# A change to a kernel

A Trainium2 kernel in raw Bass. Each change is traced through the code before it is run; then its result is given, and at the end why.

## The inputs

From the reference program:

~~~python
D_MODEL = 1024
BATCH = 1
SEQ = 256
DEPTH = 2
CHUNK = 64
HEAD_DIM = 64
ROPE_THETA = 10000.0
EPS = 1e-6
A_Q_HEADS = (D_MODEL // 2) // HEAD_DIM
A_KV_HEADS = A_Q_HEADS // 4
A_WINDOW = 128
A_PREV_CHUNKS = A_WINDOW // CHUNK
B_KEY_DIM = 128
B_VAL_DIM = 128
B_HEADS = (D_MODEL // 2) // B_VAL_DIM
B_BLOCK = 32
C_HEADS = D_MODEL // HEAD_DIM
C_PREV_CHUNKS = 8
REL_CLIP = 128
D_FF = 2816
CONV_WIDTH = 3
A_Q_DIM = A_Q_HEADS * HEAD_DIM
A_KV_DIM = A_KV_HEADS * HEAD_DIM
B_QK_DIM = B_HEADS * B_KEY_DIM
B_V_DIM = B_HEADS * B_VAL_DIM
EVEN_IN = A_Q_DIM + 2 * A_KV_DIM + 2 * B_QK_DIM + 2 * B_V_DIM
EVEN_MIX = A_Q_DIM + B_V_DIM
EVEN_SPLITS = (A_Q_DIM,
               A_Q_DIM + A_KV_DIM,
               A_Q_DIM + 2 * A_KV_DIM,
               A_Q_DIM + 2 * A_KV_DIM + B_QK_DIM,
               A_Q_DIM + 2 * A_KV_DIM + 2 * B_QK_DIM,
               A_Q_DIM + 2 * A_KV_DIM + 2 * B_QK_DIM + B_V_DIM)
C_DIM = C_HEADS * HEAD_DIM
ODD_IN = 3 * C_DIM
DEPTH_2 = 1
def setup_inputs(seed=0):
    out = dict(first_inputs(seed))
    for name, value in second_inputs(seed + 1).items():
        if name != "x":
            out[name + "_2"] = value
    return out
def setup_inputs(seed=0):
    import zlib
    import numpy as np
    out = dict(_drawn_inputs(seed))
    spreads = {}
    factors = {'even_sinks': 8.0,
     'hgrn_norm_w': 2.735,
     'ffn_conv_b': 3.299,
     'g_mix_2': 3.317,
     'b_forget_2': 40.728,
     'g_q_moba_2': 8.0,
     'g_k_moba_2': 8.0,
     'g_q_fox_2': 8.0,
     'g_k_fox_2': 8.0,
     'g_q_mem_2': 8.0,
     'g_k_mem_2': 8.0,
     'g_mem_2': 8.0,
     'g_ffn_2': 4.08}
    for name, (base, spread) in spreads.items():
        noise = np.random.default_rng([zlib.crc32(name.encode()), seed]).standard_normal(out[name].shape)
        drawn = base * np.exp(spread * noise) if base else spread * noise
        out[name] = jnp.asarray(drawn.astype(out[name].dtype))
    for name, factor in factors.items():
        out[name] = (out[name] * factor).astype(out[name].dtype)
    return out
~~~

## The kernel

This version passes the check below. Parts that the changes do not touch are left out, as marked.

~~~python
from contextlib import ExitStack
import numpy as np
import concourse.bass as bass
from concourse import mybir
F32 = mybir.dt.float32
F32R = mybir.dt.float32r
U32 = mybir.dt.uint32
ALU = mybir.AluOpType
ACT = mybir.ActivationFunctionType
AX = mybir.AxisListType
P = 128
S = 256
NT = S // P
D = 1024
KD = D // P
FF = 2816
KF = FF // P
HD = 64
EPS = 1e-6
# ... lines 20 to 46 left out
LEAD, TAIL, LEADS = 6, 7, 3
# ... lines 48 to 57 left out
        both, last_owner = [], -1
# ... lines 59 to 75 left out
TAILS = ["even_out", "down0", "odd_out", "down1", "merge_out", "down2"]
# ... lines 77 to 80 left out
def constants():
    f = np.float32
    tok = np.arange(S, dtype=f)[:, None]
# ... lines 84 to 157 left out
def build(nc, dram, out):
    with ExitStack() as ctx:
        def sb(name, shape, dt=F32, stack=ctx):
            return stack.enter_context(nc.sbuf_tensor(name, [P, *shape], dt))
        sems = {}
        def sem(name):
            sems[name] = ctx.enter_context(nc.semaphore(name))
            return sems[name]
# ... lines 166 to 171 left out
        y_hi, y_lo = y_both[:, 0], y_both[:, 1]
        gain = sb("gain", [2, D])
        xhat = sb("xhat", [NT, D])
# ... lines 175 to 179 left out
        pt = sb("pt", [2, 512])
        ident = sb("ident", [P])
# ... lines 182 to 193 left out
        ss = sb("ss", [2, 2, 2])
        ms = sb("ms", [2, 2])
# ... lines 196 to 206 left out
        first_gain = sb("first_gain", [KD])
# ... lines 208 to 251 left out
        ps = ctx.enter_context(nc.psum_tensor("ps", [P, 8, 512], F32))
# ... lines 253 to 258 left out
        def hi_at(n):
            return hi[:, AT[n][0]:AT[n][0] + UNIT]
        def lo_at(n):
# ... lines 262 to 267 left out
        ncum_kept = nc.dram_tensor("ncum_kept", (8, S), F32, kind="Internal").ap()
        ncum_rows = [ncum_low[:, i, :] for i in range(4)] + [ncum_high[:, i, :] for i in range(4)]
        fox_mask = qc[:, :, 0:384]
        qc_t = xhat[:, 0, :].rearrange("p (a b) -> p a b", a=4)
        m_sum = xhat[:, :, :].rearrange("p t n -> p (t n)").rearrange("p (k s) -> p k s", s=S)
        raw_in = [sem(f"raw_in{i}") for i in range(RAW)]
# ... lines 274 to 280 stand in the diff
        unit_used = sem("unit_used")
        tile_done = sem("tile_done")
        set_up = sem("set_up")
        scaled_ms, summed_ms, rooted = sem("scaled_ms"), sem("summed_ms"), sem("rooted")
        squared, weighed, normed, resid = sem("squared"), sem("weighed"), sem("normed"), sem("resid")
        turned, y_hi_done, y_lo_done = sem("turned"), sem("y_hi_done"), sem("y_lo_done")
# ... lines 287 to 331 left out
        def qk_place(j, f):
            if j == 0:
                return ps[:, 2 + f, 0:S]
            return ps[:, 6 + f, S * (j % 2):S * (j % 2) + S]
        def up_place(j, f):
            if j < LEADS:
                return ps[:, j, f * S:(f + 1) * S]
            return ps[:, (4 + 2 * (j - LEADS)) % 8 + f, :]
        def both_parts(j, i):
            b = (4 + 2 * (j - LEADS)) % 8
            return ps[:, b:b + 2, i * S:(i + 1) * S]
        def sums(layer, j):
            return (KF - LEADS) * layer + j + 1 - LEADS
        def lead_place(layer, j, t):
            b = (2 - 2 * t if layer == 1 else 2 * t) + j // 2
            return ps[:, b, (j % 2) * 256:(j % 2) * 256 + 256]
        def ahead(j):
            return 11 + j if j < 4 else 2 * j + 7
        def turns_before(stage):
            return 4 * stage - 4 * (stage > 5)
        def scaled_count(a):
# ... lines 353 to 358 stand in the diff
            return ps[:, b, :]
        def head_junk(i):
            return rot[:, :] if i < 2 else hv[:, i - 2, :] if i < 4 else whole(junk[i % 2])
        def two_banks(b):
            return ps[:, b:b + 2, :].rearrange("p a b -> p (a b)")
        def split4(ap):
            return ap.rearrange("p (a b) -> p a b", a=4)
        def token_half(y, kh, t):
            return y[:, 4 * kh:4 * kh + 4, t * P:(t + 1) * P]
        @block.sync
        def _(sp):
# ... lines 370 to 394 left out
            GAIN_AT = {FIRST["fill"] + 4: (2, 3), FIRST["up0"] + 10: (4, 5), FIRST["odd_qk"] + 4: (6, 7), FIRST["up1"] + 10: (8, 9),
                       FIRST["both_v"] + 6: (10,)}
            NCUM_AT = next(n for n in range(UNITS) if GIVER[n] >= FIRST["gates"] + 9)
            sp.dma_start(h[:, 0, 0:512], dram["x"][0:P, 0:512]).then_inc(x_half_in, 16)
            sp.dma_start(h[:, 0, 512:D], dram["x"][0:P, 512:D]).then_inc(x_in[0], 16)
            sp.dma_start(ident[:, :], dram["c_ident"]).then_inc(ident_in, 16)
# ... lines 401 to 407 stand in the diff
                    for t in range(NT):
                        sp.dma_start(mem_x[:, t, :], dram["mem"][t * P:(t + 1) * P, :]).then_inc(mem_in[t], 16)
                for g in GAIN_AT.get(n, ()):
                    gain_load(g)
                if n >= FEW:
# ... lines 413 to 433 left out
        def _(pool):
            pool.memset(half[:, :], -0.5).then_inc(set_up, 1)
            def root(*gains):
                for t in range(NT):
                    for g in gains:
# ... lines 439 to 445 stand in the diff
                        else:
                            pool.wait_ge(summed_ms, n - 4)
                        pool.tensor_tensor(rstd[:, g % 2, t:t + 1], ms[:, g % 2, t:t + 1], half[:, 0:1], ALU.pow).then_inc(rooted, 1)
            def head_roots(i, nh, d):
                pool.wait_ge(head_sum, i + 1)
                pool.tensor_scalar(hm[:, i % 2, :nh], hs[:, i % 2, :nh], 1.0 / d, EPS, ALU.mult, ALU.add).then_inc(head_ms, 1)
                pool.wait_ge(head_ms, i + 1)
                pool.tensor_tensor(hr[:, i % 2, :nh], hm[:, i % 2, :nh], half[:, :nh], ALU.pow).then_inc(head_root, 1)
            def low(layer):
                for j in range(KF):
                    if layer == 0 and j == 10:
                        for i in range(2, 4):
                            head_roots(i, 4, P)
                    pool.wait_ge(h_hi_done, KF * layer + j + 1)
                    pool.tensor_tensor(h_lo[:, j, :], pt[:, j % 2, :S], h_hi[:, j, :].bitcast(F32), ALU.subtract).then_inc(h_lo_done, 1)
# ... lines 461 to 467 stand in the diff
                for c in range(2):
                    cols = slice(512 * c, 512 * c + 512)
                    pool.tensor_tensor(xhat[:, t, cols], mem_x[:, t, cols], gain[:, 1, cols], ALU.mult).then_inc(weighed, 1)
            root(1)
            pool.wait_ge(exp_done, 2)
            pool.wait_ge(key_made, 1)
            pool.wait_ge(qf_evac, 4)
            pool.tensor_tensor(whole(hd), whole(hk), whole(hd), ALU.mult).then_inc(dec_done, 1)
            pool.tensor_tensor(whole(hq), whole(hq), whole(he), ALU.mult).then_inc(dec_done, 1)
            pool.wait_ge(const_in, 16 * 7)
            pool.wait_ge(hg_evac, 1)
            for t in range(NT):
                pool.tensor_tensor(hg[:, t, :], hg[:, t, :], hw[:, :], ALU.mult).then_inc(gated, 1)
# ... lines 481 to 504 left out
        def _(act):
            done = [0]
            def round_unit(n):
                w = WIDTH[n]
                act.wait_ge(raw_in[n % RAW], 16 * (n // RAW + 1))
                act.activation(hi_at(n)[:, :w], raw_at(n)[:, :w], ACT.Copy).then_inc(hi_done, 1)
            def units(upto):
                while done[0] < upto:
                    round_unit(done[0])
                    done[0] += 1
            def square(g, t, halves, waits):
                for i in range(2):
                    if g:
                        act.wait_ge(squared, 2 * norm_count(g, t) - 2)
                    act.wait_ge(*waits[i])
                    act.activation(junk[t][:, i, :], halves[i], ACT.Square, scale=D ** -0.5,
                                   accum_out=ss[:, g % 2, t, i:i + 1]).then_inc(squared, 1)
# ... lines 522 to 527 left out
            def turned_hi(stage, base, dst, tiles=(0, 1)):
                for t in tiles:
                    for kh in range(2):
                        act.wait_ge(turned, turns_before(stage) + 2 * t + kh + 1)
                        act.activation(token_half(dst, kh, t), split4(bank(base + 2 * t + kh)), ACT.Copy).then_inc(y_hi_done, 1)
# ... lines 533 to 564 left out
            def feed_forward(layer):
                up = FIRST[f"lead{layer}"]
                J0 = KF * layer
                def copy(j):
                    act.wait_ge(hmul, J0 + j + 1)
                    act.activation(h_hi[:, j, :], pt[:, j % 2, :S], ACT.Copy).then_inc(h_hi_done, 1)
                act.wait_ge(lead_made, 2 * layer + 1)
                act.activation(xhat[:, 0, 0:512], bank(2 if layer == 1 else 0), ACT.Copy).then_inc(lead_copied, 1)
                act.wait_ge(lead_made, 2 * layer + 2)
                act.activation(xhat[:, 0, 512:768], lead_place(layer, 2, 0), ACT.Copy).then_inc(lead_copied, 1)
                units(up + 10)
                act.wait_ge(unit_used, up + 4)
                act.activation(xhat[:, 1, 0:512], bank(0 if layer == 1 else 2), ACT.Copy).then_inc(lead_copied, 1)
                for j in range(KF):
                    if j < LEADS:
                        act.wait_ge(lead_turned, LEADS * layer + j + 1)
                    else:
                        act.wait_ge(unit_used, up + 2 * j + 2)
                        act.activation(pr[:, j % 2, :].rearrange("p (a b) -> p a b", a=2), both_parts(j, 1), ACT.Copy).then_inc(low_part, 1)
# ... lines 584 to 587 left out
                    if layer < 2:
                        act.activation(sc[:, j % 2, :S], g, ACT.Identity, scale=conv[:, layer, j, 2:3],
# ... lines 590 to 599 left out
                    if layer == 0 and j == 9:
                        for t in range(NT):
                            head_square(2 + t, mk[:, t, :].rearrange("p (a b) -> p a b", a=4), 4, P)
                copy(KF - 1)
                if layer == 0:
                    for t in range(NT):
# ... lines 606 to 623 stand in the diff
            units(FIRST["even_f"] + 2)
            for t in range(NT):
                act.wait_ge(rooted, norm_count(1, t))
                for c in range(2):
                    act.wait_ge(weighed, half_count(1, t, c))
                    cols = slice(512 * c, 512 * c + 512)
                    act.activation(xhat[:, t, cols], xhat[:, t, cols], ACT.Copy, scale=rstd[:, 1, t:t + 1]).then_inc(normed, 1)
# ... lines 631 to 633 left out
            for u in range(2):
                act.wait_ge(unit_used, FIRST["even_f"] + 2 * u + 2)
                act.activation(hf[:, 2 * u:2 * u + 2, :].rearrange("p a b -> p (a b)"), bank(u), ACT.Sigmoid).then_inc(qf_evac, 1)
# ... lines 637 to 640 left out
            act.activation(whole(hk), whole(hf), ACT.Copy, scale=-1.0, bias=1.0).then_inc(key_made, 1)
# ... lines 642 to 645 left out
            act.activation(hq[:, 0:2, :].rearrange("p a b -> p (a b)"), bank(2), ACT.Copy).then_inc(qf_evac, 1)
            act.wait_ge(cum_done, 1)
            act.activation(whole(he), whole(hc), ACT.Exp).then_inc(exp_done, 1)
            act.activation(whole(hd), whole(hc), ACT.Exp, scale=-1.0).then_inc(exp_done, 1)
# ... lines 650 to 653 left out
            act.activation(hq[:, 2:4, :].rearrange("p a b -> p (a b)"), bank(3), ACT.Copy).then_inc(qf_evac, 1)
            units(last("even_i"))
            for b in range(2):
                act.wait_ge(a_turned, b + 1)
                act.activation(q_t[:, :, b * P:(b + 1) * P], split4(bank(b)), ACT.Copy, scale=HD ** -0.5).then_inc(a_evac, 1)
            act.wait_ge(a_turned, 3)
            act.activation(k_t[:, :], ps[:, 6, :S], ACT.Copy).then_inc(a_evac, 1)
            units(FIRST["fill"] + 2)
            for t in range(NT):
                act.wait_ge(kend_turned, t + 1)
                act.activation(kend[:, t, :], bank(7 - t), ACT.Copy).then_inc(kend_evac, 1)
            def fill_copy(p):
                act.wait_ge(unit_used, FIRST["fill"] + 2 * p + 2)
                dst = (hg, mk, mv)[p // 2][:, :, 256 * (p % 2):256 * (p % 2) + 256]
                act.activation(dst, bank(6).rearrange("p (t c) -> p t c", t=NT), ACT.Copy).then_inc(fill_evac, 1)
            def even_hi(kh, t, i):
                act.wait_ge(turned, 4 * 2 + i)
                act.activation(token_half(y_hi, kh, t), split4(bank(EVEN_TURN[kh][t])), ACT.Copy).then_inc(y_hi_done, 1)
# ... lines 672 to 698 left out
            def out_hi(e):
                act.wait_ge(mixed, ATT["c"][0] + 4 * e + 4)
                act.activation(y2_hi[:, 2 * e:2 * e + 2, :], mixed_bank(2 * e), ACT.Copy).then_inc(y_hi_done, 1)
            units(last("odd_v") + 4)
            act.wait_ge(unit_used, last("odd_v"))
            act.activation(v1[:, 0, :], two_banks(4), ACT.Copy).then_inc(v_evac, 1)
            act.activation(warm[:, :], half[:, 8:16], ACT.Exp)
            for j in range(9):
                if j < 8:
                    act.wait_ge(unit_used, FIRST["odd_qk"] + 2 * j + 1)
                    act.activation(q1_t[:, j, :], qk_place(j, 0), ACT.Copy, scale=HD ** -0.5).then_inc(q_evac, 1)
# ... lines 710 to 726 left out
            act.activation(qkm[:, 0, :], two_banks(4), ACT.Copy).then_inc(m_evac, 1)
# ... lines 728 to 733 left out
            act.activation(v2[:, 0, :], two_banks(0), ACT.Copy).then_inc(v2_evac, 1)
            units(last("fox_qk") + 2)
            act.wait_ge(unit_used, last("fox_qk"))
            act.activation(qkf[:, 0, :], two_banks(4), ACT.Copy).then_inc(f_evac, 1)
# ... lines 738 to 744 left out
            for t in range(NT):
                act.activation(qc[:, t, :], bank(2 * t), ACT.Copy).then_inc(c_evac, 1)
# ... lines 747 to 751 left out
            def gate_copy(u):
                act.wait_ge(unit_used, FIRST["gates"] + 2 * u + 2)
                act.activation(gate[:, 2 * u:2 * u + 2, :].rearrange("p a b -> p (a b)"), bank(6 + u % 2), ACT.Copy).then_inc(gate_evac, 1)
            def heads_copy(first, n, dst, q_tiles, base):
                for b in range(n):
                    kh, t = b % 2, b // 2
                    act.wait_ge(heads_turned, first + b + 1)
                    act.activation(token_half(dst, kh, t), split4(bank(base + b)), ACT.Copy,
                                   scale=HD ** -0.5 if kh == 0 else 1.0).then_inc(heads_evac, 1)
            def branch_hi(i):
                act.wait_ge(mixed, (28, 32, 36, 40, 42, 44)[i])
                act.activation(branch_y(0, i // 2)[:, 2 * (i % 2):2 * (i % 2) + 2, :], mixed_bank(2 * i), ACT.Copy).then_inc(br_hi, 1)
# ... lines 764 to 768 left out
            for k in range(10):
# ... lines 770 to 772 left out
                if k == 0:
                    for t in range(NT):
                        act.wait_ge(heads_turned, 8 + t + 1)
                        act.activation(qc_t[:, :, t * P:(t + 1) * P], split4(bank(4 + t)), ACT.Copy, scale=P ** -0.5).then_inc(heads_evac, 1)
                if k == 1:
                    act.wait_ge(forget, 1)
                    act.activation(fz[:, 2, :], fz[:, 1, :], ACT.Exp, scale=-1.0).then_inc(forget_e, 1)
# ... lines 780 to 799 left out
            for c in range(2):
                act.wait_ge(br_sum, 2 + c + 1)
                act.activation(h_hi[:, 4 * c:4 * c + 4, :], m_sum[:, 4 * c:4 * c + 4, :], ACT.Copy).then_inc(merged_hi, 1)
# ... lines 803 to 812 left out
        def _(pe):
            def wait_unit(n):
                pe.wait_ge(lo_done, n + 1)
            def tokens_unit(name, n, t, base, y, splits, lo_last=False, y_lo_at=None):
                yh, yl = y
                k, tok = n - FIRST[name], slice(t * P, (t + 1) * P)
                for i, (x, w) in enumerate(((yh, hi_at), (yl, hi_at), (yh, lo_at)) if lo_last else ((yh, hi_at), (yh, lo_at), (yl, hi_at))):
                    if i == 2 and lo_last:
                        wait_unit(n)
                    if i == 2 and y_lo_at is not None:
                        pe.wait_ge(y_lo_done, y_lo_at)
# ... lines 824 to 834 left out
            def tokens_by(name, base, y, splits=((0, 512), (512, 512)), entry=None, stage=None, before_last=lambda: None, needs=None, turn_next=lambda: None):
                n0, n1 = FIRST[name], last(name)
                def part(n, t, **how):
                    return tokens_unit(name, n, t, base, y, splits, **how)
                def by_tile(first, count, leads, is_tail):
                    for n in range(first, first + count):
                        last_lead = leads and n == first + count - 1
                        if last_lead:
                            pe.wait_ge(hi_done, n + 1)
                        else:
                            wait_unit(n)
                        if needs is not None:
                            pe.wait_ge(*needs(n - n0))
                        if leads and n == n0 + 4:
                            pe.wait_ge(y_lo_done, 4 * stage + 2)
# ... lines 850 to 854 left out
                    for n in range(first, first + count):
                        y_at = 4 * stage + 3 + (n - n0) // 4 if leads and n - n0 in (0, 4) else None
                        if y_at:
                            pe.wait_ge(y_hi_done, y_at)
                        if is_tail and n == last(name) - 2:
                            turn_next()
                        if n == UNITS - 1:
                            last_unit(y)
# ... lines 863 to 869 stand in the diff
                    pe.wait_ge(y_lo_done, 4 * stage + 4)
                tail = n1 - TAIL if name in TAILS else n1
                while n < tail:
                    if n == n1 - 2:
                        before_last()
                    wait_unit(n)
                    if needs is not None:
                        pe.wait_ge(*needs(n - n0))
# ... lines 878 to 880 left out
                if name in TAILS:
                    by_tile(n, TAIL, False, True)
            def features_of(n, outs, y, nk=KD, cols=P, stage=None):
                pe.wait_ge(lo_done, n + 1)
                yh, yl = y
                for f, dst in enumerate(outs):
                    for k in range(nk):
                        if stage is not None and k % 4 == 0:
                            pe.wait_ge(y_lo_done, 4 * stage + 3 + k // 4)
                        at = slice(k * cols + f * P, k * cols + (f + 1) * P)
                        for w, x, first, final in ((hi_at, yh, True, False), (hi_at, yl, False, False), (lo_at, yh, False, True)):
                            mm = pe.matmul(dst, w(n)[:, at], x(k), start=first and k == 0, stop=final and k == nk - 1)
                return mm
            def features_pair(n, dst):
                pe.wait_ge(lo_done, n + 1)
# ... lines 896 to 902 left out
            def turn(stage, src, base, t, ready, count):
                for kh in range(2):
                    pe.wait_ge(ready, 2 * count - 1 + kh if ready is normed else count)
                    for kk in range(4):
                        mm = pe.transpose(ps[:, base + 2 * t + kh, kk * P:(kk + 1) * P],
                                          src[:, t, (4 * kh + kk) * P:(4 * kh + kk + 1) * P], ident[:, :])
                    mm.then_inc(turned, 1)
            def enter(stage, base, name, out_base, ready=normed, counts=None, y=None, turned_first=False, **more):
                counts = counts or [2 * NORM_OF_TURN[stage] + 1, 2 * NORM_OF_TURN[stage] + 2]
                if not turned_first:
                    turn(stage, xhat, base, 0, ready, counts[0])
                    warm_up(3)
                pe.wait_ge(y_lo_done, 4 * stage + 1)
                tokens_by(name, out_base, y or Y, entry=lambda t: turn(stage, xhat, base, t, ready, counts[1]), stage=stage, **more)
# ... lines 917 to 961 left out
            def mix(hh):
# ... lines 963 to 965 left out
                for t in range(NT):
                    for kt in range(t + 1):
                        mm = pe.matmul(place(hh, t), pt[:, hh % 2, i * P:(i + 1) * P], v(kt), start=kt == 0, stop=kt == t)
                        i += 1
                mm.then_inc(mixed, 1)
            def mix_pair(stage, p):
# ... lines 972 to 974 left out
                for kt in range(NT):
                    for i in range(2):
                        _, _, v = operands(stage, 2 * p + i)
                        mm = pe.matmul(dst[HD * i:HD * i + HD, kt * P:S], v(kt), pt[:, (a + i) % 2, S * kt:S * kt + (S, P)[kt]],
# ... lines 979 to 981 left out
            def mix_memory(hh):
# ... lines 983 to 985 left out
                for kt in range(NT):
                    mm = pe.matmul(mixed_bank(hh)[:, hh % 2, :], v(kt), pt[:, a % 2, S * kt:S * kt + S], start=kt == 0, stop=kt == 1)
                mm.then_inc(mixed, 1)
            Y = (y_hi, y_lo)
            def warm_up(n):
                for _ in range(n):
                    pe.matmul(ps[:, 7, 0:S], ones[:, 0:P], ones[:, :], start=True, stop=True)
# ... lines 993 to 999 stand in the diff
            for f in range(4):
                if f == 1:
                    pe.wait_ge(roped, 2)
                    for t in range(NT):
                        turn(1, xhat, 4, t, normed, 3 + t)
                n = FIRST["even_q"] + f
                features_of(n, [ps[:, 2 + f // 2, (f % 2) * S:(f % 2 + 1) * S]], of_tiles(Y)).then_inc(unit_used, 1)
            pe.wait_ge(qf_evac, 2)
            pe.wait_ge(y_lo_done, 8)
            for t in range(NT):
                turn_heads(qk, t, 0, t, a_turned)
            for t in range(NT):
                mm = pe.transpose(ps[:, 6, t * P:(t + 1) * P], qk[:, t, 512:640], ident[:, :])
            mm.then_inc(a_turned, 1)
            for n in range(FIRST["even_i"], last("even_i")):
                wait_unit(n)
                for t in range(NT):
                    for kk in range(2):
                        k = 2 * (n - FIRST["even_i"]) + kk
                        for x, w in ((y_hi, hi_at), (y_hi, lo_at), (y_lo, hi_at)):
                            mm = pe.matmul(ps[:, 4 + t, :], x[:, k, t * P:(t + 1) * P], w(n)[:, 512 * kk:512 * kk + 512],
                                           start=k == 0 and x is y_hi and w is hi_at, stop=k == KD - 1 and x is y_lo)
                mm.then_inc(unit_used, 1)
            def fill(first, a, b):
                for i, k in ((first + step // KD, step % KD) for step in range(a, b)):
# ... lines 1025 to 1055 left out
            def even_part(u, t):
                n, k, tok = FIRST["even_out"] + u, (u + 4) % 8, slice(t * P, (t + 1) * P)
# ... lines 1058 to 1073 left out
            for t in range(NT):
                tok = slice(t * P, (t + 1) * P)
# ... lines 1076 to 1106 left out
            pe.wait_ge(y_lo_done, 9)
# ... lines 1108 to 1116 left out
            pe.wait_ge(y_lo_done, 10)
            even_part(0, 1)
            pe.wait_ge(y_lo_done, 11)
# ... lines 1120 to 1122 left out
            pe.wait_ge(y_lo_done, 12)
# ... lines 1124 to 1127 left out
            def feed_forward(layer, stage, base, turn_next=lambda: None):
                up = FIRST[f"lead{layer}"]
                def lead(t):
                    tok = slice(t * P, (t + 1) * P)
                    for j in range(LEADS):
                        for half_ in range(2):
                            n = up + 2 * j + half_
                            last_lead = t == 0 and n == up + 2 * LEADS - 1
                            if last_lead:
                                pe.wait_ge(hi_done, n + 1)
# ... lines 1138 to 1140 left out
                            if j == 0:
                                pe.wait_ge(y_hi_done, 4 * stage + 2 * t + half_ + 1)
# ... lines 1143 to 1194 left out
            def out_part(k, t):
                n, tok = FIRST["odd_out"] + k, slice(t * P, (t + 1) * P)
# ... lines 1197 to 1315 left out
        def _(dve):
# ... lines 1317 to 1321 left out
            def units(upto):
                while done[0] < upto:
                    split_unit(done[0])
                    done[0] += 1
# ... lines 1326 to 1339 left out
            def norm(g, r, t, src):
                if r == 1:
                    dve.wait_ge(turned, 2 * t + 2)
                weigh(g, t, [src[:, t, 0:512], src[:, t, 512:D]])
                scale(g, t)
            def scale(g, t):
                dve.wait_ge(rooted, norm_count(g, t))
                for c in range(2):
                    dve.wait_ge(weighed, half_count(g, t, c))
                    cols = slice(512 * c, 512 * c + 512)
                    dve.tensor_scalar(xhat[:, t, cols], xhat[:, t, cols], rstd[:, g % 2, t:t + 1], None, ALU.mult).then_inc(normed, 1)
            def turned_lo(stage, base, dst, dst_hi, tiles=(0, 1)):
                for t in tiles:
                    for kh in range(2):
                        dve.wait_ge(y_hi_done, 4 * stage + 2 * t + kh + 1)
                        dve.tensor_tensor(token_half(dst, kh, t), split4(bank(base + 2 * t + kh)),
                                          token_half(dst_hi, kh, t).bitcast(F32), ALU.subtract).then_inc(y_lo_done, 1)
            def mean_square(g, t):
                dve.wait_ge(squared, 2 * norm_count(g, t))
                dve.tensor_scalar(ms[:, g % 2, t:t + 1], ss[:, g % 2, t, 0:1], ss[:, g % 2, t, 1:2], EPS, ALU.add, ALU.add).then_inc(summed_ms, 1)
            def weigh_product(g, t, base, *ready):
                weigh(g, t, [bank(base[t]), bank(base[t] + 1)], (1, 0), [ready, (squared, 2 * norm_count(g, t) - 1)])
            def add_product(g, p, t):
# ... lines 1363 to 1365 left out
                for c in range(2):
                    cols = slice(512 * c, 512 * c + 512)
                    dve.scalar_tensor_tensor(h[:, t, cols], xhat[:, t, cols], rstd[:, g % 2, t:t + 1], h[:, t, cols],
                                             ALU.mult, ALU.add).then_inc(resid, 1)
                dve.wait_ge(resid, 4 * p + 2 * t + 2)
            def norms_between(g, p, base, name, stage, turn_base):
                dve.wait_ge(turned, turns_before(stage))
# ... lines 1373 to 1388 left out
            def add_residual(name, base, t):
                for c in range(2):
                    if name == "down2" and t == 1 and c == 0:
                        dve.wait_ge(half_made, 1)
                    else:
                        dve.wait_ge(*((tile_done, TAILS.index(name) + 1) if t == 0 else (unit_used, last(name))))
                    cols = slice(512 * c, 512 * c + 512)
                    dve.tensor_tensor(h[:, t, cols], bank(base + 2 * t + c), h[:, t, cols], ALU.add).then_inc(resid, 1)
                dve.wait_ge(resid, 4 * (4 + (name == "down2")) + 2 * t + 2)
            def head_sums(i, nh, d):
                dve.wait_ge(head_sq, i + 1)
                dve.tensor_reduce(hs[:, i % 2, :nh], head_junk(i)[:, :nh * d].rearrange("p (a b) -> p a b", a=nh),
                                  AX.X, ALU.add).then_inc(head_sum, 1)
# ... lines 1402 to 1409 left out
            def scores_max(stage, hh):
# ... lines 1411 to 1414 left out
                if stage == "x":
                    dve.tensor_reduce(top[:, col, :], ps[:, a % 2, :].rearrange("p (t k) -> p t k", t=NT), AX.X, ALU.max).then_inc(row_max, 1)
                else:
# ... lines 1418 to 1421 left out
                    for t in range(NT):
                        c = slice(P * t, P + S * t)
                        add = {"a": window[:, c], "m": causal[:, c], "f": fox_mask[:, hh % 2, c]}.get(stage)
                        if stage == "c":
                            add = bias[:, hh % 4, (P if t == 0 else 0):S]
# ... lines 1427 to 1431 left out
                dve.tensor_scalar(neg[:, col, :], top[:, col, :], -1.0, None, ALU.mult).then_inc(maxed, 1)
            def probs_copy(stage, hh):
# ... lines 1434 to 1438 left out
                dve.tensor_copy(pt[:, a % 2, :n], ps[:, 2 + a % 2, :n]).then_inc(probs_copied, 1)
            def scale_outputs():
# ... lines 1441 to 1443 left out
                for t in range(NT):
                    dve.tensor_tensor(heads_view(xhat[:, t, 0:512], HD), heads_view(bank(4 + t), HD),
                                      rec[:, 0:8, t:t + 1].to_broadcast([P, 8, HD]), ALU.mult).then_inc(attended, 1)
# ... lines 1447 to 1450 left out
            def feed_forward(layer):
# ... lines 1452 to 1455 left out
                dve.tensor_copy(xhat[:, 1, 512:768], lead_place(layer, 2, 1)).then_inc(lead_copied, 1)
                for j in range(KF):
                    x, v = (up_place(j, 0), up_place(j, 1)) if j < LEADS else (pr[:, j % 2, 0:S], pr[:, j % 2, S:])
                    if j >= LEADS:
                        p = pr[:, j % 2, :].rearrange("p (a b) -> p a b", a=2)
                        dve.wait_ge(low_part, sums(layer, j))
                        dve.tensor_tensor(p, both_parts(j, 0), p, ALU.add).then_inc(summed, 1)
                        dve.wait_ge(summed, sums(layer, j))
                        units(up + ahead(j) - 1)
                    if layer < 2:
                        c = sc[:, j % 2, :S]
                        dve.wait_ge(conv_begun, J0 + j + 1)
                        link(dve.scalar_tensor_tensor(c[:, 1:S], x[:, 0:S - 1], conv[:, layer, j, 1:2], c[:, 1:S], ALU.mult, ALU.add))
                        dve.scalar_tensor_tensor(c[:, 2:S], x[:, 0:S - 2], conv[:, layer, j, 0:1], c[:, 2:S],
                                                 ALU.mult, ALU.add).then_inc(conv_done, 1)
# ... lines 1471 to 1474 left out
                    dve.tensor_tensor(pt[:, j % 2, :S], v, sc[:, j % 2, S:], ALU.mult).then_inc(hmul, 1)
                    units(up + ahead(j))
                    if layer == 0 and j == 10:
                        for t in range(NT):
                            head_sums(2 + t, 4, P)
                    if layer == 0 and j in (12, 13):
                        m = heads_view(mk[:, j - 12, :], P)
                        head_scale(2 + j - 12, m, m, 4, P)
# ... lines 1483 to 1517 stand in the diff
            units(last("even_f"))
            dve.wait_ge(lb_sig, 1)
            dve.tensor_scalar(lb[:, 1, :], lb[:, 0, :], -1.0, 1.0, ALU.mult, ALU.add).then_inc(lb_done, 1)
            dve.wait_ge(unit_used, last("even_a"))
            for t in range(NT):
# ... lines 1523 to 1525 left out
                cos, sin, nsin = (rope_a[:, i, t:t + 1, :].to_broadcast([P, 10, 32]) for i in range(3))
                dve.tensor_tensor(o[:, :, 0:32], x[:, :, 0:32], cos, ALU.mult)
                dve.tensor_tensor(o[:, :, 32:64], x[:, :, 32:64], cos, ALU.mult)
                dve.tensor_tensor(w[:, :, 0:32], x[:, :, 32:64], nsin, ALU.mult)
                dve.tensor_copy(va[:, t, :], two_banks(4 + 2 * t)[:, 640:768])
                link(dve.tensor_tensor(w[:, :, 32:64], x[:, :, 0:32], sin, ALU.mult))
                dve.tensor_tensor(qk[:, t, :], qk[:, t, :], rot[:, :], ALU.add).then_inc(roped, 1)
# ... lines 1533 to 1537 left out
            for hh in range(HB):
                ins = dve.tensor_scalar(hf[:, hh, :], hf[:, hh, :], lb[:, 1, hh:hh + 1], lb[:, 0, hh:hh + 1], ALU.mult, ALU.add)
# ... lines 1540 to 1548 left out
            dve.tensor_tensor(whole(hf).rearrange("p (n l) -> p n l", l=BLK), blocks[:, :, BLK - 1:BLK].to_broadcast([P, HB * NBLK, BLK]),
                              blocks, ALU.subtract).then_inc(last_done, 1)
# ... lines 1551 to 1553 left out
            dve.tensor_tensor(whole(hc), whole(hk), whole(hf), ALU.mult).then_inc(dec_done, 1)
            units(FIRST["fill"] + 2)
            dve.wait_ge(unit_used, last("even_i"))
            for t in range(NT):
                dve.tensor_copy(hv[:, t, :], bank(4 + t)).then_inc(hv_evac, 1)
# ... lines 1559 to 1561 left out
            for t in range(NT):
                dve.wait_ge(st_made, t + 1)
                dve.copy_predicated(s_t[:, t, :, :], mask, split4(bank(2 + t))).then_inc(st_evac, 1)
# ... lines 1565 to 1577 left out
            def hgrn_scale(t):
# ... lines 1579 to 1581 left out
                dve.tensor_tensor(xhat[:, t, 512:1024], xhat[:, t, 512:1024], hg[:, t, :], ALU.mult).then_inc(hgrn_out, 1)
            def even_lo(kh, t, i):
                dve.wait_ge(y_hi_done, 4 * 2 + i)
                dve.tensor_tensor(token_half(y_lo, kh, t), split4(bank(EVEN_TURN[kh][t])), token_half(y_hi, kh, t).bitcast(F32),
                                  ALU.subtract).then_inc(y_lo_done, 1)
            for hh in range(8):
# ... lines 1588 to 1598 left out
                if hh == 7:
                    even_lo(1, 0, 1)
                    dve.wait_ge(maxed, 8)
                    dve.tensor_tensor(snk, neg[:, 0:8, :], rows_in[:, 0:8].rearrange("p (a b) -> p a b", b=1).to_broadcast([P, 8, 2]),
                                      ALU.add).then_inc(dve_sink, 1)
# ... lines 1604 to 1619 left out
            def out_lo(e):
                dve.wait_ge(y_hi_done, 4 * 5 + e + 1)
                dve.tensor_tensor(y2_lo[:, 2 * e:2 * e + 2, :], mixed_bank(2 * e), y2_hi[:, 2 * e:2 * e + 2, :].bitcast(F32),
                                  ALU.subtract).then_inc(y_lo_done, 1)
# ... lines 1624 to 1626 left out
            dve.wait_ge(turned, 20)
# ... lines 1628 to 1788 left out
~~~

## The check

Each version is built for the chip and then run in the instruction-level simulator with its race detector on. The run must end, and the outputs must be finite and agree with the reference within bounds. A version can fail by a data race, a semaphore race, a deadlock, NaN or inf, wrong values, a read of memory that it has not written, or a refusal by the build. The simulator fills memory that was never written with NaN and refuses most reads of bytes that still belong to an earlier tile. The race detector takes semaphore waits and drains, with what follows from them, as order. Queue order serves between TensorE's matmuls and transposes, except in the row-tile case below; on another engine it does not order a compute instruction's write after an earlier compute instruction's read, whatever the distance. It also counts as data races, when nothing orders them, two engines on one PSUM bank and 32-partition quadrant, reads included; two matmuls from different row tiles of one tiling mode into one bank and quadrant; and two Pool instructions in which different Q7 cores both read or both write the same 16 partitions, the cores being counted from each operand's start partition. A wait on an engine's compute instruction covers its earlier compute instructions. Most reads of SBUF or PSUM bytes last written under another tensor's name are refused, padding included.

## Change 1, to the kernel above

~~~diff
--- before.py
+++ after.py
@@ -274,7 +274,7 @@
         early_in, const_in, ident_in = sem("early_in"), sem("const_in"), sem("ident_in")
         x_in, x_half_in, mem_in = [sem("x_in0"), sem("x_in1")], sem("x_half_in"), [sem("mem_in0"), sem("mem_in1")]
         gain_in = [sem("gain_in0"), sem("gain_in1")]
-        first_gain_in, input_weighed = sem("first_gain_in"), sem("input_weighed")
+        first_gain_in, first_hi, first_lo = sem("first_gain_in"), sem("first_hi"), sem("first_lo")
         bias_in = [sem(f"bias_in{i}") for i in range(4)]
         out_in, half_made = sem("out_in"), sem("half_made")
         hi_done, lo_done = sem("hi_done"), sem("lo_done")
@@ -353,6 +353,8 @@
             return a + 1 - ATT["c"][0]
         def mixed_bank(p):
             return ps[:, 4 + p // 2 % 2, :].rearrange("p (a b) -> p a b", b=S)
+        def input_turned(k):
+            return ps[:, k // 2, k % 2 * P:k % 2 * P + P]
         def whole(tile):
             return tile[:, :, :].rearrange("p a b -> p (a b)")
         def bank(b):
@@ -401,7 +403,7 @@
             for n in range(UNITS):
                 if n == 1:
                     sp.dma_start(first_gain[:, :], dram["first_gain"]).then_inc(first_gain_in, 16)
-                if n == 2:
+                if n == 5:
                     sp.dma_start(h[:, 1, :], dram["x"][P:S, :]).then_inc(x_in[1], 16)
                 if n == FEW:
                     gain_load(1)
@@ -439,7 +441,9 @@
                         n = norm_count(g, t)
                         if n == 1:
                             pool.wait_ge(set_up, 1)
-                        if g < 2:
+                        if g == 0:
+                            pool.wait_ge(scaled_ms, n)
+                        elif g == 1:
                             pool.wait_ge(squared, 2 * n)
                             pool.tensor_scalar(ms[:, g % 2, t:t + 1], ss[:, g % 2, t, 0:1], ss[:, g % 2, t, 1:2], EPS, ALU.add, ALU.add).then_inc(scaled_ms, 1)
                             pool.wait_ge(scaled_ms, n)
@@ -461,7 +465,7 @@
             pool.memset(ones[:, :], 1.0).then_inc(set_up, 1)
             pool.memset(s_t[:, :, :, :], 0.0).then_inc(set_up, 1)
             root(0)
-            pool.wait_ge(turned, 4)
+            pool.wait_ge(y_lo_done, 4)
             pool.wait_ge(gain_in[1], 16)
             for t in range(NT):
                 pool.wait_ge(mem_in[t], 16)
@@ -606,18 +610,24 @@
                         act.wait_ge(mk_turned, t + 1)
                         act.activation(mk_t[:, :, t * P:(t + 1) * P], split4(bank(2 + t)), ACT.Copy).then_inc(mk_evac, 1)
                 units(last(f"down{layer}"))
-            def input_hi(t, kh):
-                act.wait_ge(input_weighed, 2 * t + kh + 1)
-                act.activation(token_half(y_hi, kh, t), split4(pt[:, kh, :]), ACT.Copy).then_inc(y_hi_done, 1)
+            def input_hi(t, *ks):
+                for k in ks:
+                    act.wait_ge(turned, 2 * t + k // 4 + 1)
+                    act.activation(y_hi[:, k, t * P:(t + 1) * P], input_turned(k), ACT.Copy,
+                                   scale=first_gain[:, k:k + 1]).then_inc(first_hi if k % 4 < 3 else y_hi_done, 1)
             square_tokens(0, 0, h, (x_half_in, 16), (x_in[0], 16))
             units(1)
-            input_hi(0, 0)
+            act.wait_ge(first_gain_in, 16)
+            input_hi(0, 0, 1)
             units(2)
-            input_hi(0, 1)
+            input_hi(0, 2, 3)
+            units(4)
+            input_hi(0, 4, 5)
+            units(5)
+            input_hi(0, 6, 7)
             square_tokens(0, 1, h, (x_in[1], 16), (x_in[1], 16))
-            units(5)
-            input_hi(1, 0)
-            input_hi(1, 1)
+            units(8)
+            input_hi(1, *range(8))
             units(last("even_a"))
             for t in range(NT):
                 square_tokens(1, t, mem_x, (mem_in[t], 16), (mem_in[t], 16))
@@ -863,7 +873,7 @@
                         else:
                             part(n, 1, y_lo_at=y_at).then_inc(unit_used, 1)
                 n = n0
-                lead = 5 if name == "even_a" else n1 - n0 - TAIL if name in TAILS else LEAD
+                lead = n1 - n0 - TAIL if name in TAILS else LEAD
                 if stage is not None and lead:
                     by_tile(n, lead, True, False)
                     n += lead
@@ -993,7 +1003,35 @@
             pe.wait_ge(set_up, 2)
             warm_up(6)
             pe.wait_ge(ident_in, 16)
-            enter(0, 0, "even_a", 4, splits=((0, 512), (512, 256)))
+            def first_part(k, t):
+                tok, g = slice(t * P, (t + 1) * P), 2 * t + k // 4
+                for x, w in ((y_hi, hi_at), (y_lo, hi_at), (y_hi, lo_at)):
+                    if w is lo_at:
+                        pe.wait_ge(lo_done, k + 1)
+                    elif x is y_hi:
+                        pe.wait_ge(hi_done, k + 1)
+                        pe.wait_ge(*((first_hi, 3 * g + k % 4 + 1) if k % 4 < 3 else (y_hi_done, g + 1)))
+                    else:
+                        pe.wait_ge(*((first_lo, 3 * g + k % 4 + 1) if k % 4 < 3 else (y_lo_done, g + 1)))
+                    for c, cw in ((0, 512), (512, 256)):
+                        mm = pe.matmul(ps[:, 4 + 2 * t + c // 512, :cw], x[:, k, tok], w(k)[:, c:c + cw],
+                                       start=k == 0 and w is hi_at and x is y_hi, stop=k == KD - 1 and w is lo_at)
+                return mm
+            def turn_input(t):
+                for k in range(KD):
+                    if k % 4 == 0:
+                        pe.wait_ge(normed, 2 * t + k // 4 + 1)
+                    mm = pe.transpose(input_turned(k), xhat[:, t, k * P:(k + 1) * P], ident[:, :])
+                    if k % 4 == 3:
+                        mm.then_inc(turned, 1)
+            turn_input(0)
+            for k in range(KD):
+                if k == KD - 1:
+                    pe.wait_ge(y_lo_done, 2)
+                    turn_input(1)
+                first_part(k, 0)
+            for k in range(KD):
+                first_part(k, 1).then_inc(unit_used, 1)
             for f in range(4):
                 n = FIRST["even_f"] + f
                 features_of(n, [ps[:, f // 2, (f % 2) * S:(f % 2 + 1) * S]], of_tiles(Y)).then_inc(unit_used, 1)
@@ -1483,35 +1521,34 @@
                         head_gains(m, 4, P, 384).then_inc(mk_ready, 1)
                 units(last(f"down{layer}"))
             def scale_input(t):
+                dve.wait_ge(squared, 2 * t + 2)
+                dve.tensor_scalar(ms[:, 0, t:t + 1], ss[:, 0, t, 0:1], ss[:, 0, t, 1:2], EPS, ALU.add, ALU.add).then_inc(scaled_ms, 1)
                 dve.wait_ge(x_in[t], 16)
                 dve.wait_ge(rooted, norm_count(0, t))
                 for c in range(2):
                     cols = slice(512 * c, 512 * c + 512)
                     dve.tensor_scalar(xhat[:, t, cols], h[:, t, cols], rstd[:, 0, t:t + 1], None, ALU.mult).then_inc(normed, 1)
-            def weigh_input(t, kh):
-                dve.wait_ge(turned, 2 * t + kh + 1)
-                g = first_gain[:, 4 * kh:4 * kh + 4].rearrange("p (a b) -> p a b", b=1).to_broadcast([P, 4, P])
-                dve.tensor_tensor(split4(pt[:, kh, :]), split4(bank(2 * t + kh)), g, ALU.mult).then_inc(input_weighed, 1)
-            def input_lo(t, kh):
-                dve.wait_ge(y_hi_done, 2 * t + kh + 1)
-                dve.tensor_tensor(token_half(y_lo, kh, t), split4(pt[:, kh, :]), token_half(y_hi, kh, t).bitcast(F32),
-                                  ALU.subtract).then_inc(y_lo_done, 1)
+            def input_lo(t, *ks):
+                for k in ks:
+                    g, tok = 2 * t + k // 4, slice(t * P, (t + 1) * P)
+                    dve.wait_ge(*((first_hi, 3 * g + 2) if k % 4 < 2 else (y_hi_done, g + 1)))
+                    dve.scalar_tensor_tensor(y_lo[:, k, tok], input_turned(k), first_gain[:, k:k + 1],
+                                             y_hi[:, k, tok].bitcast(F32), ALU.mult, ALU.subtract).then_inc(first_lo if k % 4 < 3 else y_lo_done, 1)
             dve.wait_ge(x_half_in, 16)
             scale_input(0)
+            units(1)
             dve.wait_ge(first_gain_in, 16)
-            weigh_input(0, 0)
-            units(1)
-            input_lo(0, 0)
-            weigh_input(0, 1)
+            input_lo(0, 0, 1)
             units(2)
-            input_lo(0, 1)
+            input_lo(0, 2, 3)
             units(4)
+            input_lo(0, 4, 5)
+            units(5)
+            input_lo(0, 6, 7)
+            units(6)
             scale_input(1)
-            units(5)
-            for kh in range(2):
-                weigh_input(1, kh)
-            for kh in range(2):
-                input_lo(1, kh)
+            units(8)
+            input_lo(1, *range(8))
             units(FIRST["even_f"])
             dve.wait_ge(early_in, 16 * 4)
             dve.tensor_tensor(lb_d[:, :], lb_in[:, 0:HB], lb_in[:, HB:2 * HB], ALU.subtract).then_inc(lb_sub, 1)
~~~

### Trace

1. The diff in order.
   - Semaphores: `input_weighed` goes; `first_hi` and `first_lo` come.
   - `input_turned(k)`: bank k//2, columns 0-127 or 128-255, so banks 0-3 serve both token tiles.
   - SP: the `x_in[1]` load moves from n==2 to n==5.
   - Pool `root`: g==0 waits `scaled_ms` only; the xhat rewrite now waits `y_lo_done` 4 instead of `turned` 4.
   - ACT: `input_hi` works per k from PSUM with scale `first_gain`.
   - PE: the even_a case leaves `lead`; `enter(0, ...)` becomes `first_part` and `turn_input`.
   - DVE: `scale_input` computes `ms`; `weigh_input` goes; `input_lo` is a `scalar_tensor_tensor`.

2. Sums of `scaled_ms`. DVE increments it for t=0 and 1; Pool waits 1 and 2 in `root(0)`. In `root(1)` Pool increments it itself and waits 3 and 4. Could a Pool increment satisfy a wait meant for DVE? Pool's first increment follows its own wait for 2, so both DVE increments have already arrived. From g=2 on, `summed_ms` with n-4 is used, and that is untouched by this change.

3. Old readers of `ss` and `ms`. DVE reads `ss[:, 0, t]` after `squared` 2t+2, which means both ACT halves. ACT rewrites `ss[:, 0]` at g=2. It has passed `rooted` norm_count(1, t) by then, and `rooted` follows Pool's `scaled_ms` wait, which follows the DVE read. Pool reads `ms[:, 0, t]` after the DVE write, and DVE then waits `rooted`. These orders hold.

4. Turned banks, t=0. `turn_input(0)` writes banks 0-1, `turned`=1, then banks 2-3, `turned`=2. ACT k=0,1 reads bank 0 and brings `first_hi` to 2. DVE k=0,1 waits 3*0+2=2, so it enters bank 0 after ACT left it. ACT k=2,3 reads bank 1: `first_hi`=3, `y_hi_done`=1; DVE k=2,3 waits `y_hi_done` 1. k=4,5: `first_hi` 4, 5, and DVE waits 5. k=6,7: `first_hi` 6, `y_hi_done` 2. ACT and DVE never share a bank, and the PE half in progress is in the other pair. The Trainium skill's PSUM page makes two engines in one bank and quadrant a collision, reads included, so this pairing matters.

5. t=1 reuses banks 0-3. Can PE overwrite what is still being read? `pe.wait_ge(y_lo_done, 2)` stands before `turn_input(1)`; the second increment is DVE's k=7, which covers DVE's earlier reads, and DVE had waited `y_hi_done` 2, which covers ACT's. In t=1, g=2: DVE k=0 waits `first_hi` 8 = 6+2, right. g=3: k=4 waits 11 = 9+2. Then even_f writes banks 0-1 from the start: `first_part(7, 1)` waited `y_lo_done` 4, after the last read. Closed.

6. `first_part` counts and flags. t=0, k=0: `hi_done` 1, `first_hi` 1, `first_lo` 1, `lo_done` 1. k=3: `y_hi_done` 1, `y_lo_done` 1. t=1, k=5: g=3, `first_hi` and `first_lo` 11 of 12. k=7: both y counts 4. Outputs: t=0 banks 4-5, t=1 banks 6-7, 512 and 256 columns; start once per bank at k=0, stop at the last lo product. `warm_up` left data in bank 7, but start on k=0 overwrites columns 0-255. The `unit_used` increments are 8, one per t=1 unit, when both tiles have read that unit. The RoPE read of banks 4-7 waits `last("even_a")`.
   Totals after the stage: `turned` 4, `normed` 4, `y_hi_done` 4, `y_lo_done` 4, the bases of the later 4*stage waits.

7. Does the queue order deadlock? ACT: squares 0, units(1), `first_gain_in`, k 0-1, units(2), k 2-3, units(4), k 4-5, units(5), k 6-7, squares 1, units(8), t=1. DVE: scale 0, units 1, 2, 4, 5 between pairs, units(6), scale 1, units(8), t=1. DVE's unit 5 needs `hi_done` 6, which ACT gives after squares 1; those wait only `x_in[1]`, issued by SP before load 5 and after loads 0-4. `first_gain` is issued before load 1. If a raw slot is freed by the split, loads 6 and 7 need at most earlier splits, and DVE has 6 without waiting on PE. PE waits `normed` 3 before `first_part(7, 0)`; DVE's scale 1 needs no PE result of k=7. No cycle appears.

8. Is room for all eight units certain? Before, five were held over both tiles; now unit 7 must arrive before the first `unit_used`. A load that waited for unit 0's space would stop everything. The table lines for `AT` and `GIVER` are left out. Two facts shown: `by_tile(n, TAIL, ...)` holds seven units of the output projections, 7*1024=7168 columns at width D, while eight even_a units of 768 are 6144. With packing by `WIDTH` it fits; with equal slots of UNIT it would rest on an unseen slot count. No printed line shows a failure.

9. Operands. ACT Copy with a per-partition scale is already used with `rstd`. The DVE instruction has one PSUM tensor, one SBUF tensor and a [P,1] scalar, with partitions from 0; the VectorE limit of one PSUM tensor input in the Trainium skill's PSUM page is kept. ACT and DVE each wait `first_gain_in` before the first use. `y_hi` carries the rounded product, and lo is the unrounded product minus it, so values agree with the old path.

10. Pool overwriting xhat. `y_lo_done` 4 follows `y_hi_done` 4, which follows `turned` 4, so the transposes have finished reading. `scale_input(1)` writes only tile 1, read after `normed` 3 and 4. `pt` is simply unused here now.

11. Removed waits. Those in `enter` and `tokens_by` for even_a were for y and units; even_f reads both tiles of y_hi and y_lo after PE's own `y_lo_done` 4. `tile_done` is indexed by `TAILS`, which lacks even_a.

12. Weighing. The riskiest new access is the second transposition into banks 0-3, closed by `pe.wait_ge(y_lo_done, 2)`. The remaining doubt is the unseen unit space, which would show as a hang. The forecast is that the check is met.

Verdict before the run: it passes the check (chance of passing: 80 in 100).

### Result

The version passed the check. It also gave the right result on a Trainium2 chip.

## Why change 1 passed

A near version failed with a data race:

~~~text
PsumBankConflict: PSUM bank conflict (core 0): DVE READ(ps) and the earlier Activation READ(ps) both use PSUM bank 0, partitions 0-31, and nothing orders them: the earlier instruction is Activation instruction #8 and engine DVE is only synchronized with Activation instructions through #4.
Prior Instruction I-1103 : ACT Activation wait:S[turned]>=1 out=[dt.float32r@y_both_set+768:[[4096, 128], [1, 128]]] in=[dt.float32@ps_set+384:[[4096, 128], [1, 128]], 0, dt.float32@first_gain_set+3:[[8, 128], [1, 1]], 0] func=ActivationFunctionType.Copy  update:S[y_hi_done]++1
[cut]
~~~

From that version to this one (the hunks that bear on the fault; 3 others are left out):

~~~diff
--- before.py
+++ after.py
@@ -612,5 +614,5 @@
                 for k in ks:
                     act.wait_ge(turned, 2 * t + k // 4 + 1)
-                    act.activation(y_hi[:, k, t * P:(t + 1) * P], ps[:, 2 * t + k // 4, k % 4 * P:k % 4 * P + P], ACT.Copy,
+                    act.activation(y_hi[:, k, t * P:(t + 1) * P], input_turned(k), ACT.Copy,
                                    scale=first_gain[:, k:k + 1]).then_inc(first_hi if k % 4 < 3 else y_hi_done, 1)
             square_tokens(0, 0, h, (x_half_in, 16), (x_in[0], 16))
~~~

The place most easily broken is PSUM sharing between ACT and DVE: `input_hi` and `input_lo` now both read the transposed input straight from `ps`, where the old `weigh_input` read it on DVE alone.

The near version kept four 128-column blocks per bank (`ps[:, 2 * t + k // 4, ...]`). Its DVE wait is not printed, but by the message it did not cover ACT's last read of the bank, so ACT could still be reading a later block there. The message shows this: Activation instruction #8, I-1103, reads offset 384 with scale `first_gain_set+3`, so k=3 of bank 0, while DVE is ordered only through #4. The DVE instruction is not named; it is likely an `input_lo` for a smaller k.

Now `return ps[:, k // 2, k % 2 * P:k % 2 * P + P]` puts two blocks in a bank, and `(first_hi, 3 * g + 2) if k % 4 < 2 else (y_hi_done, g + 1)` waits for ACT's second read of the pair. As tile 1 then reuses banks 0-3, `pe.wait_ge(y_lo_done, 2)` holds `turn_input(1)` until DVE has read tile 0's k=7.

The deciding rule, that two engines on one bank and quadrant collide even when both read, stands in the check, the PSUM skill page and the message.

The trace in hindsight. The forecast was right. Step 4 decided it, with step 5 for the reuse of the banks: the waits recount as `first_hi` 2 and 5, `y_hi_done` 1 and 2 for tile 0, and 8 and 11 for tile 1.

Step 7 is false in "DVE has 6 without waiting on PE". Before `units(6)` DVE runs `input_lo(0, 6, 7)`, which waits `y_hi_done` 2, and ACT gives that only after `turned` 2 from PE's `turn_input(0)`. The same order still has no cycle: `turn_input(0)` stands before PE's waits on the units, and its own waits are for `normed` 1 and 2, which DVE's `scale_input(0)` gives earlier.

Step 8 rested on left-out lines (`AT`, `GIVER`); the pass settles that doubt about room for eight units, and shows that the raw slots of step 7's conditional caused no hang.

To carry over. When a change lets ACT and DVE read the same PSUM results block by block, check that each wait covers the other engine's last access to the whole bank, not just to the same block, and that a reused bank is rewritten only after its last reader.
